# A change to a kernel

A Trainium2 kernel in Tile for eight cores. Each change is traced through the code before it is run; then its result is given, and at the end why.

## The inputs

From the reference program:

~~~python
D_MODEL = 2048
BATCH = 1
SEQ = 256
DEPTH = 1
CHUNK = 64
EPS = 1e-6
M_HEADS = 8
M_QK_DIM = 128
M_V_DIM = D_MODEL // M_HEADS
M_CONV = 4
M_QK = M_HEADS * M_QK_DIM
M_V = M_HEADS * M_V_DIM
A_HEADS = 32
A_KV_HEADS = 4
A_HEAD_DIM = D_MODEL // A_HEADS
A_Q = A_HEADS * A_HEAD_DIM
A_KV = A_KV_HEADS * A_HEAD_DIM
WINDOW = 128
WINDOW_CHUNKS = WINDOW // CHUNK
P_HEADS = 8
P_KEYS = 128
P_EXPERTS = P_KEYS * P_KEYS
P_TOPK = 16
P_QDIM = 256
P_HALF = P_QDIM // 2
P_TOKEN_BLOCK = 128
IN_SPLITS = (M_QK, M_QK, M_V, M_V, M_HEADS, M_HEADS, A_Q, A_KV, A_KV, D_MODEL, D_MODEL)
N_IN = M_QK * 2 + M_V * 2 + M_HEADS * 2 + A_Q + A_KV * 2 + D_MODEL * 2
kernel_name = "hybrid_mlstm_swa_sink_peer_block"
_drawn_inputs = setup_float32
def setup_float32(seed: int = 0) -> dict:
    key = jax.random.key(0)
    ks = jax.random.split(key, 20)
    f32 = jnp.float32
    L = DEPTH
    def nrm(k, shape, scale):
        return jax.random.normal(k, shape, f32) * scale
    return {
        'x': jax.random.normal(ks[0], (BATCH, SEQ, D_MODEL), f32),
        'norm1_w': 1.0 + nrm(ks[1], (L, D_MODEL), 0.02),
        'w_in': nrm(ks[2], (L, D_MODEL, N_IN), D_MODEL ** -0.5),
        'conv_w': nrm(ks[3], (L, M_CONV, 2 * M_QK), M_CONV ** -0.5),
        'b_igate': nrm(ks[4], (L, M_HEADS), 0.1),
        'b_fgate': 3.0 + 3.0 * jax.random.uniform(ks[5], (L, M_HEADS), f32),
        'mlstm_norm_w': 1.0 + nrm(ks[6], (L, M_V_DIM), 0.02),
        'q_norm_w': 1.0 + nrm(ks[7], (L, A_HEAD_DIM), 0.02),
        'k_norm_w': 1.0 + nrm(ks[8], (L, A_HEAD_DIM), 0.02),
        'sinks': nrm(ks[9], (L, A_HEADS), 0.5),
        'w_proj_m': nrm(ks[10], (L, M_V, D_MODEL), M_V ** -0.5),
        'w_proj_a': nrm(ks[11], (L, A_Q, D_MODEL), A_Q ** -0.5),
        'w_out': nrm(ks[12], (L, D_MODEL, D_MODEL), D_MODEL ** -0.5),
        'norm2_w': 1.0 + nrm(ks[13], (L, D_MODEL), 0.02),
        'w_peer_q': nrm(ks[14], (L, D_MODEL, P_HEADS * P_QDIM), D_MODEL ** -0.5),
        'sub_keys': nrm(ks[15], (L, 2, P_KEYS, P_HALF), P_HALF ** -0.5),
        'expert_u': nrm(ks[16], (L, P_EXPERTS, D_MODEL), D_MODEL ** -0.5),
        'expert_v': nrm(ks[17], (L, P_EXPERTS, D_MODEL), P_HEADS ** -0.5),
    }
def setup_float32(seed=0):
    import zlib
    import numpy as np
    out = dict(_drawn_inputs(seed))
    spreads = {}
    factors = {'b_igate': 64.0,
     'mlstm_norm_w': 10.242,
     'q_norm_w': 8.0,
     'k_norm_w': 7.537,
     'sinks': 8.0,
     'norm2_w': 8.895}
    for name, (base, spread) in spreads.items():
        noise = np.random.default_rng([zlib.crc32(name.encode()), seed]).standard_normal(out[name].shape)
        drawn = base * np.exp(spread * noise) if base else spread * noise
        out[name] = __import__('jax').numpy.asarray(drawn.astype(out[name].dtype))
    for name, factor in factors.items():
        out[name] = (out[name] * factor).astype(out[name].dtype)
    return out
def setup_inputs():
    return {k: jnp.asarray(v).astype(jnp.bfloat16) for k, v in setup_float32(0).items()}
~~~

## The kernel

This version passes the check below.

~~~python
from contextlib import ExitStack
from concourse import mybir
import concourse.bass as bass
ACT = mybir.ActivationFunctionType
ALU = mybir.AluOpType
AX = mybir.AxisListType
BF = mybir.dt.bfloat16
HF = mybir.dt.float16
F32 = mybir.dt.float32
U16 = mybir.dt.uint16
GROUPS = [list(range(8))]
EPS = 1e-6
KB = 1024
XS = 1.0 / 64
NL = 56
def input_shard_spec():
    ax = ("core_a", "core_b", "hbm")
    return {
        "expert_u": (None, ax, None),
        "expert_v": (None, ax, None),
        "w_proj_m": (None, None, ax),
        "w_proj_a": (None, None, ax),
        "w_peer_q": (None, None, ax),
        "sinks": (None, ax),
        "b_igate": (None, ax),
        "b_fgate": (None, ax),
    }
def kernel(tc, ins, outs):
    nc = tc.nc
    V, A, PE, PL, SP = nc.vector, nc.scalar, nc.tensor, nc.gpsimd, nc.sync
    out = outs[0]
    es = ExitStack()
    big = es.enter_context(tc.sbuf_pool(name="big", bufs=1))
    cst = es.enter_context(tc.sbuf_pool(name="cst", bufs=1))
    ptr = es.enter_context(tc.psum_pool(name="ptr", bufs=2))
    pmm = es.enter_context(tc.psum_pool(name="pmm", bufs=6))
    def at(shape, dt, kb, name):
        return big.tile(shape, dt, name=name, offset=int(kb * KB))
    cur = {"scr": 16 * KB}
    def scr(shape, dt, name, zone="scr"):
        n = 1
        for d in shape[1:]:
            n *= d
        n *= 4 if dt == F32 else 2
        n = (n + 31) // 32 * 32
        o = cur[zone]
        cur[zone] = o + n
        return big.tile(shape, dt, name=name, offset=o)
    def mm(name="mm", shape=(128, 512), dt=F32):
        return pmm.tile(list(shape), dt, name=name, tag="mm")
    def trt(shape, name="tr", dt=HF):
        return ptr.tile(list(shape), dt, name=name, tag="tr")
    ET = mybir.EngineType
    SYNC = mybir.DependencyInfo(mybir.DependencyClass.Sync, mybir.DependencyReason.DATA)
    def after(inst, dep):
        tc.add_manual_dep(getattr(inst, "ins", inst), getattr(dep, "ins", dep).name, SYNC, reason="load order")
        return inst
    pid = nc.partition_id()
    es.enter_context(tc.manual_schedule(engines={ET.PE, ET.Activation, ET.DVE, ET.SP, ET.Pool}))
    uT = [at([128, 8, 4, 32, 2], BF, 4 * j, f"uT{j}") for j in range(16)]
    us = {}
    wqk = at([128, 16, 256], BF, 64, "wqk")
    wvm = at([128, 16, 256], BF, 72, "wvm")
    wom = at([128, 16, 256], BF, 80, "wom")
    wqa = at([128, 16, 256], BF, 88, "wqa")
    wkv = at([128, 16, 144], BF, 96, "wkv")
    wg = [at([128, 16, 256], BF, 100.5, "wgm"), at([128, 16, 256], BF, 108.5, "wga")]
    xt = at([128, 2, 2048], BF, 128, "xt")
    xnT = at([128, 16, 256], HF, 136, "xnT")
    hall = [at([128, 8, 512], HF, 144, "hmall"), at([128, 8, 512], HF, 152, "haall")]
    wpj = [at([128, 16, 256], BF, 160, "wpm"), at([128, 16, 256], BF, 168.5, "wpa")]
    xown = cst.tile([128, 2, 256], BF, name="xown")
    ident = cst.tile([128, 128], BF, name="ident")
    idh = cst.tile([128, 128], HF, name="idh")
    identf = cst.tile([128, 128], F32, name="identf")
    onesf = cst.tile([128, 128], F32, name="onesf")
    tri = scr([128, 128], F32, "tri")
    io2 = cst.tile([128, 128, 2], HF, name="io2")
    io16 = cst.tile([128, 16], HF, name="io16")
    epst = cst.tile([128, 1], F32, name="epst")
    epsx = cst.tile([128, 1], F32, name="epsx")
    onesb = cst.tile([128, 128], BF, name="onesb")
    onesh = cst.tile([128, 128], HF, name="onesh")
    stg = scr([16, 128], BF, "stg")
    stgb = scr([16, 128], BF, "stgb")
    smol = cst.tile([128, 6], BF, name="smol")
    skn = scr([128, 2, 128], BF, "skn")
    zer = scr([128, 128], BF, "zer")
    V.memset(ident[:], 0.0)
    V.memset(zer[:], 0.0)
    V.memset(stgb[:], 0.0)
    V.memset(epst[:], EPS)
    V.memset(epsx[:], EPS * XS ** 2)
    V.memset(onesf[:], 1.0)
    V.memset(onesb[:], 1.0)
    V.memset(onesh[:], 1.0)
    xin = ins["x"][0].rearrange("(b p) d -> p b d", p=128)
    win = ins["w_in"][0].rearrange("(k p) c -> p k c", p=128)
    kp = lambda ap: ap.rearrange("(k p) c -> p k c", p=128)
    uin = ins["expert_u"][0].rearrange("(j p) d -> p j d", p=128)
    vin = ins["expert_v"][0].rearrange("(j p) d -> p j d", p=128)
    def uload(j, aa=range(4)):
        if j not in us:
            us[j] = at([128, 8, 512], BF, (117, 184.5, 176.5, 117, 184.5, 176.5, 117, 184.5)[j], f"us{j}")
        src = ins["expert_u"][0][256 * j:256 * j + 256, :].rearrange("(g y) (a d) -> a y g d", y=32, a=4)
        return [SP.dma_start(out=us[j][32 * a:32 * a + 32, :, :], in_=src[a]) for a in aa]
    def ut(j, hh=(0, 1)):
        for h in hh:
            V.transpose(out=uT[2 * j + h][:].rearrange("p b g y m -> p g b (y m)").bitcast(F32),
                        in_=us[j][:, 4 * h:4 * h + 4, :].bitcast(F32).rearrange("p g (b x) -> p g b x", x=32))
    SP.dma_start(out=xt[:, 0, :], in_=xin[:, 0, :])
    SP.dma_start(out=xt[:, 1, :], in_=xin[:, 1, :])
    A.preload_act_table_set("natural_log_exp_and_others")
    A.dma_start(out=stg[:], in_=ins["norm1_w"][0].rearrange("(k p) -> k p", p=128))
    A.dma_start(out=stgb[4:12, :], in_=ins["conv_w"][0].rearrange("j (a c) -> j a c", a=2)[:, :, bass.ds(pid * 128, 128)])
    A.dma_start(out=stgb[12:13, 0:64], in_=ins["q_norm_w"][0:1, :])
    A.dma_start(out=stgb[13:14, 0:64], in_=ins["k_norm_w"][0:1, :])
    PL.affine_select(out=ident[:], in_=ident[:], pattern=[[-1, 128]], compare_op=ALU.not_equal, fill=1.0, base=0, channel_multiplier=1)
    PL.dma_start(out=smol[:, 0:1], in_=ins["b_igate"][0].partition_broadcast(128))
    PL.dma_start(out=smol[:, 1:2], in_=ins["b_fgate"][0].partition_broadcast(128))
    PL.dma_start(out=smol[:, 2:6], in_=ins["sinks"][0].partition_broadcast(128))
    n2row = scr([1, 256], BF, "n2row")
    PL.dma_start(out=n2row[:].rearrange("o (a c) -> o a c", a=4), in_=ins["norm2_w"].rearrange("o (a r c) -> o a r c", a=4, r=8)[:, :, bass.ds(pid, 1), :].rearrange("o a r c -> o a (r c)"))
    PL.dma_start(out=stgb[2:4, :], in_=ins["mlstm_norm_w"][0].rearrange("(k p) -> k p", p=128))
    for h in range(2):
        SP.dma_start(out=wqa[:, 8 * h:8 * h + 8, :], in_=win[:, 8 * h:8 * h + 8, bass.ds(pid * 256 + 6160, 256)])
    SP.dma_start(out=wvm[:], in_=win[:, :, bass.ds(pid * 256 + 2048, 256)])
    kvh = pid // 2
    SP.dma_start(out=wkv[:, :, 0:16], in_=win[:, :, 6144:6160])
    SP.dma_start(out=wkv[:, :, 16:80], in_=win[:, :, bass.ds(kvh * 64 + 8208, 64)])
    SP.dma_start(out=wkv[:, :, 80:144], in_=win[:, :, bass.ds(kvh * 64 + 8464, 64)])
    SP.dma_start(out=wqk[:, :, 0:128], in_=win[:, :, bass.ds(pid * 128, 128)])
    SP.dma_start(out=wqk[:, :, 128:256], in_=win[:, :, bass.ds(pid * 128 + 1024, 128)])
    SP.dma_start(out=wom[:], in_=win[:, :, bass.ds(pid * 256 + 4096, 256)])
    SP.dma_start(out=wg[1][:], in_=win[:, :, bass.ds(pid * 256 + 10768, 256)])
    SP.dma_start(out=wg[0][:], in_=win[:, :, bass.ds(pid * 256 + 8720, 256)])
    SP.dma_start(out=skn[:], in_=ins["sub_keys"][0].rearrange("c k h -> k c h"))
    SP.dma_start(out=wpj[1][:], in_=kp(ins["w_proj_a"][0]))
    PL.affine_select(out=tri[:], in_=onesf[:], pattern=[[1, 128]], compare_op=ALU.is_ge, fill=0.0, base=0, channel_multiplier=-1)
    PL.iota(io2[:], pattern=[[1, 128], [0, 2]], base=0, channel_multiplier=0, allow_small_or_imprecise_dtypes=True)
    PL.iota(io16[:], pattern=[[1, 16]], base=0, channel_multiplier=0, allow_small_or_imprecise_dtypes=True)
    dmy = cst.tile([128, 8], F32, name="dmy")
    ss = cst.tile([128, 2, 2], F32, name="ss")
    sst = cst.tile([128, 2], F32, name="sst")
    lg = cst.tile([128, 2], F32, name="lg")
    rs1 = cst.tile([128, 2], F32, name="rs1")
    jnk = [[at([128, 1024], BF, 178.5 + 2 * b, f"jnk{b}") for b in range(2)], [at([128, 1024], BF, 182.5 + 2 * b, f"jnl{b}") for b in range(2)]]
    KG = ((0, 4, 1), (4, 7, 0), (7, 11, 1), (11, 13, 0), (13, 16, 1))
    NW = (30, 2, 3)
    vec = cst.tile([128, 32], F32, name="vec")
    wu = mm("wu")
    def warm(g):
        i0 = sum(NW[:g])
        for i in range(i0, i0 + NW[g]):
            PE.matmul(wu[:, 0:128], lhsT=ident[:], rhs=(ident if i == 0 else zer)[:], start=(i == 0), stop=(i == sum(NW) - 1))
    def xtrans(b):
        for (k0, k1, dv), t in zip(KG, xts):
            for k in range(k0, k1):
                PE.transpose(t[:, k - k0, b * 128:b * 128 + 128], xt[:, b, k * 128:k * 128 + 128], ident[:])
    def xevac(b):
        for (k0, k1, dv), t in zip(KG, xts):
            if dv:
                V.tensor_tensor(out=xnT[:, k0:k1, b * 128:b * 128 + 128], in0=t[:, 0:k1 - k0, b * 128:b * 128 + 128], in1=vec[:, k0:k1].unsqueeze(2).to_broadcast([128, k1 - k0, 128]), op=ALU.mult)
            else:
                for k in range(k0, k1):
                    A.mul(xnT[:, k, b * 128:b * 128 + 128], t[:, k - k0, b * 128:b * 128 + 128], vec[:, k:k + 1])
    warm(0)
    vt = trt([128, 16], "vt", BF)
    PE.transpose(vt[:], stg[:], ident[0:16, 0:16])
    V.tensor_scalar(out=vec[:, 0:16], in0=vt[:], scalar1=XS, scalar2=None, op0=ALU.mult)
    xts = [mm("xtr", (128, 4, 256), BF) for g in KG]
    xtrans(0)
    xevac(0)
    warm(1)
    xtrans(1)
    xevac(1)
    warm(2)
    V.tensor_copy(idh[:], ident[:])
    for b in range(2):
        A.activation(jnk[0][b][:], xt[:, b, 0:1024], ACT.Square, accum_out=ss[:, b, 0:1])
        V.scalar_tensor_tensor(out=jnk[1][b][:], in0=xt[:, b, 1024:2048], scalar=1.0, in1=xt[:, b, 1024:2048], op0=ALU.mult, op1=ALU.mult, accum_out=ss[:, b, 1:2])
    V.tensor_tensor(out=sst[:], in0=ss[:, :, 0], in1=ss[:, :, 1], op=ALU.add)
    A.activation(lg[:], sst[:], ACT.Ln, scale=XS ** 2 / 2048, bias=epsx[:])
    A.activation(rs1[:], lg[:], ACT.Exp, scale=-0.5)
    V.tensor_copy(identf[:], wu[:, 0:128])
    io1 = cst.tile([128, 16, 2], HF, name="io1")
    V.tensor_copy(io1[:], io2[:, bass.ds(pid * 16, 16), :])
    dgx = scr([128, 2, 128], HF, "dgx")
    for b in range(2):
        V.tensor_scalar(out=dgx[:, b, :], in0=idh[:], scalar1=rs1[:, b:b + 1], scalar2=None, op0=ALU.mult)
    epsb = cst.tile([128, 2], F32, name="epsb")
    hrs = cst.tile([128, 2], F32, name="hrs")
    V.tensor_scalar(out=epsb[:], in0=sst[:], scalar1=EPS * XS ** 2 / 2048, scalar2=EPS * EPS * XS ** 2, op0=ALU.mult, op1=ALU.add)
    V.tensor_scalar(out=hrs[:], in0=rs1[:], scalar1=0.5, scalar2=None, op0=ALU.mult)
    rbf = scr([128, 256], F32, "rbf")
    def nat(o, w, lo=0, n=128):
        for k in range(16):
            PE.matmul(o, lhsT=xnT[:, k, lo:lo + n], rhs=w[:, k, :], start=(k == 0), stop=(k == 15))
    def trn(o, w, c0):
        for k in range(16):
            PE.matmul(o, lhsT=w[:, k, c0:c0 + 128], rhs=xnT[:, k, :], start=(k == 0), stop=(k == 15))
    class Exchange:
        def __init__(self, *dsts):
            self.dsts = dsts
            self.cm = tc.collective(replica_groups=GROUPS, shared_outs=list(dsts), sems=len(dsts))
            self.cc = self.cm.__enter__()
            self.n = 0
            self.w = 0
            self.inc = []
        def trig(self, src, pat="R p f -> S p R f", a2a=False):
            i = self.n
            self.n += 1
            kw = {"rearrange": pat} if a2a else {"repeat": pat}
            self.inc.append(self.cc.remote_dma_broadcast_einops(self.dsts[i], src, remote_sem=self.cc.sems[i], **kw))
            return PL.memset(dmy[:], 0.0)
        def wait(self):
            i = self.w
            self.w += 1
            self.cc.wait_inc(self.cc.sems[i], self.inc[i], acquire=[self.dsts[i]])
            if self.w == len(self.dsts):
                self.cm.__exit__(None, None, None)
        def send(self, *a, **k):
            m = self.trig(*a, **k)
            self.wait()
            return m
    yall = [at([128, 8, 256], HF, 128 + 4 * m, f"yall{m}") for m in range(2)]
    xall = [at([128, 8, 256], BF, 56 + 4 * m, f"xall{m}") for m in range(2)]
    ssr = [cst.tile([128, 8, 1], F32, name=f"ssr{b}") for b in range(2)]
    iall = [cst.tile([128, 8, 48], HF, name=f"iall{b}") for b in range(2)]
    ex = Exchange(hall[1][:], hall[0][:], yall[0][:], yall[1][:], xall[0][:], ssr[0][:], xall[1][:], ssr[1][:], iall[0][:], iall[1][:])
    sg = [None, None]
    ggs = [None, None]
    def gate(z, m, mid=None):
        if m == 0:
            ggs[z] = mm("gg")
        gg = ggs[z]
        for k in range(16):
            if k == 6 and mid:
                mid()
            PE.matmul(gg[:, m * 256:m * 256 + 256], lhsT=wg[z][:, k, m * 128:m * 128 + 128], rhs=xnT[:, k, :], start=(k == 0), stop=(k == 15))
        if m == 1:
            s = at([128, 512], F32, 176.5 + 2 * z, f"sg{z}")
            sg[z] = s
    def gatef(z):
        s = sg[z]
        V.tensor_tensor(out=s[:].rearrange("p (m t) -> p m t", m=2), in0=ggs[z][:].rearrange("p (m t) -> p m t", m=2), in1=rbf[:].unsqueeze(1).to_broadcast([128, 2, 256]), op=ALU.mult)
        A.activation(s[:], s[:], ACT.Tanh, scale=0.5)
        V.tensor_scalar(out=s[:], in0=s[:], scalar1=1.0, scalar2=0.5, op0=ALU.add, op1=ALU.mult)
    for b in range(2):
        V.tensor_copy(xown[:, b, :].rearrange("p (a c) -> p a c", a=4), xt[:, b, :].rearrange("p (a r c) -> p a r c", a=4, r=8)[:, :, bass.ds(pid, 1), :].rearrange("p a r c -> p a (r c)"))
    qp = mm("qp")
    for h in range(2):
        for b in range(2):
            for k in range(8 * h, 8 * h + 8):
                PE.matmul(qp[:, b * 256:b * 256 + 256], lhsT=xnT[:, k, b * 128:b * 128 + 128], rhs=wqa[:, k, :], start=(k == 0 and b == 0), stop=(k == 15 and b == 1))
    sq = scr([128, 512], F32, "sq")
    A.activation(sq[:], qp[:], ACT.Square)
    n10 = cst.tile([128, 10], F32, name="n10")
    V.tensor_reduce(out=n10[:, 0:8], in_=sq[:].rearrange("p (a d) -> p a d", d=64), axis=AX.X, op=ALU.add)
    V.scalar_tensor_tensor(out=n10[:, 0:8].rearrange("p (b h) -> p b h", b=2), in0=n10[:, 0:8].rearrange("p (b h) -> p b h", b=2), scalar=1.0 / 64,
                           in1=epsb[:].unsqueeze(2).to_broadcast([128, 2, 4]), op0=ALU.mult, op1=ALU.add)
    A.activation(n10[:, 0:8], n10[:, 0:8], ACT.Ln)
    A.activation(n10[:, 0:8], n10[:, 0:8], ACT.Exp, scale=-0.5)
    qn = scr([128, 8, 64], HF, "qn")
    V.tensor_tensor(out=qn[:], in0=qp[:].rearrange("p (a d) -> p a d", d=64), in1=n10[:, 0:8].unsqueeze(2).to_broadcast([128, 8, 64]), op=ALU.mult)
    vau = scr([128, 2, 257], HF, "vau")
    V.memset(vau[:, :, 256:257], 1.0)
    vp = mm("vp")
    for b in range(2):
        nat(vp[:, b * 256:b * 256 + 256], wvm, b * 128)
    rp1 = trt([128, 256], "rp1", F32)
    PE.matmul(rp1[:], lhsT=onesh[:], rhs=dgx[:].rearrange("p b t -> p (b t)"), start=True, stop=True)
    V.tensor_copy(rbf[:], rp1[:])
    vt2 = trt([128, 20], "vt2", BF)
    PE.transpose(vt2[:, 0:16], stgb[:], ident[0:16, 0:16])
    for m in range(2):
        PE.transpose(vt2[:, 16 + 2 * m:17 + 2 * m], n2row[:].rearrange("o (q m) -> o m q", m=2)[:, m, :], ident[0:1, 0:1])
    V.tensor_copy(vec[:, 18:32], vt2[:, 2:16])
    V.tensor_copy(vec[:, 16:18], vt2[:, 16:20].rearrange("p (m o) -> p m o", o=2)[:, :, 0])
    kqs = cst.tile([64, 1], F32, name="kqs")
    V.scalar_tensor_tensor(out=kqs[:], in0=vec[0:64, 28:29], scalar=0.125, in1=vec[0:64, 29:30], op0=ALU.mult, op1=ALU.mult)
    mln = cst.tile([128, 2], F32, name="mln")
    V.tensor_scalar(out=mln[:], in0=vec[:, 18:20], scalar1=0.5, scalar2=None, op0=ALU.mult)
    cdg = at([128, 8, 128], BF, 176.5, "cdg")
    for j in range(8):
        V.tensor_scalar(out=cdg[:, j, :], in0=ident[:], scalar1=vec[:, 20 + 2 * (j % 4) + j // 4:21 + 2 * (j % 4) + j // 4], scalar2=None, op0=ALU.mult)
    nsk = cst.tile([128, 4], F32, name="nsk")
    V.tensor_scalar(out=nsk[:], in0=smol[:, 2:6], scalar1=-1.0, scalar2=None, op0=ALU.mult)
    kv = mm("kv")
    qt = trt([64, 4, 256], "qt")
    for c0, c1 in ((0, 80), (80, 144)):
        for b in range(2):
            nat(kv[:, b * 144 + c0:b * 144 + c1], wkv[:, :, c0:c1], b * 128)
        if c0 == 0:
            for h in range(4):
                for b in range(2):
                    PE.transpose(qt[:, h, b * 128:b * 128 + 128], qn[:, b * 4 + h, :], idh[:])
    qTa = scr([64, 4, 256], HF, "qTa")
    V.tensor_copy(qTa[:], qt[:])
    for b in range(2):
        A.mul(vau[:, b, 0:256], vp[:, b * 256:b * 256 + 256], rs1[:, b:b + 1])
    kvb = kv[:, 0:288].rearrange("p (b c) -> p b c", b=2)
    j4 = scr([128, 64], BF, "j4")
    for b in range(2):
        A.activation(j4[:], kv[:, b * 144 + 16:b * 144 + 80], ACT.Square, accum_out=n10[:, 8 + b:9 + b])
    gt = cst.tile([128, 2, 2], F32, name="gt")
    gr = cst.tile([128, 2, 2], F32, name="gr")
    for j in (1, 0):
        V.tensor_tensor(out=gr[:, j, :], in0=kvb[:, :, bass.ds(pid + 8 * j, 1)].rearrange("p b c -> p (b c)"), in1=rs1[:], op=ALU.mult)
    for j in (1, 0):
        V.tensor_scalar(out=gt[:, j, :], in0=gr[:, j, :], scalar1=smol[:, j:j + 1], scalar2=None, op0=ALU.add)
    fab = cst.tile([128, 2], F32, name="fab")
    V.scalar_tensor_tensor(out=fab[:], in0=gt[:, 1, :], scalar=-1.0, in1=gt[:, 1, :], op0=ALU.mult, op1=ALU.max)
    V.scalar_tensor_tensor(out=n10[:, 8:10], in0=n10[:, 8:10], scalar=1.0 / 64, in1=epsb[:], op0=ALU.mult, op1=ALU.add)
    A.activation(fab[:], fab[:], ACT.Exp, scale=-1.0)
    A.activation(fab[:], fab[:], ACT.Ln, bias=1.0)
    A.activation(n10[:, 8:10], n10[:, 8:10], ACT.Ln)
    A.activation(n10[:, 8:10], n10[:, 8:10], ACT.Exp, scale=-0.5)
    lf = cst.tile([128, 2], F32, name="lf")
    V.scalar_tensor_tensor(out=lf[:], in0=gt[:, 1, :], scalar=0.0, in1=fab[:], op0=ALU.min, op1=ALU.subtract)
    kn = scr([128, 2, 64], HF, "kn")
    for b in range(2):
        V.tensor_scalar(out=kn[:, b, :], in0=kv[:, b * 144 + 16:b * 144 + 80], scalar1=n10[:, 8 + b:9 + b], scalar2=None, op0=ALU.mult)
    vd = scr([128, 3, 2, 64], HF, "vd")
    for j, b, d0, d1, s0 in ((0, 0, 0, 128, 0), (1, 0, 0, 64, 64), (1, 1, 64, 128, 0), (2, 1, 0, 128, 0)):
        s1 = s0 + d1 - d0
        A.mul(vd[d0:d1, j, :, :], kv[s0:s1, b * 144 + 80:b * 144 + 144].unsqueeze(1).to_broadcast([d1 - d0, 2, 64]), rs1[s0:s1, b:b + 1])
    A.preload_act_table_set("exp_and_others")
    far = mm("far")
    qk = mm("qk")
    trn(qk[:, 0:256], wqk, 0)
    PE.matmul(far[:, 0:1], lhsT=tri[:], rhs=lf[:, 0:1], start=True, stop=True)
    PE.matmul(far[:, 1:2], lhsT=onesf[:], rhs=lf[:, 0:1], start=True, stop=False)
    PE.matmul(far[:, 1:2], lhsT=tri[:], rhs=lf[:, 1:2], start=False, stop=True)
    kt = trt([64, 256], "kt")
    for b in range(2):
        PE.transpose(kt[:, b * 128:b * 128 + 128], kn[:, b, :], idh[:])
    Fs = cst.tile([128, 2], F32, name="Fs")
    V.tensor_copy(Fs[:], far[:, 0:2])
    av = cst.tile([128, 2], F32, name="av")
    V.tensor_tensor(out=av[:], in0=gt[:, 0, :], in1=Fs[:], op=ALU.subtract)
    kTa = scr([64, 256], HF, "kTa")
    V.tensor_scalar(out=kTa[:], in0=kt[:], scalar1=kqs[:], scalar2=None, op0=ALU.mult)
    trn(qk[:, 256:512], wqk, 128)
    for b in range(2):
        PE.transpose(far[0:1, 2 + b * 128:130 + b * 128], av[:, b:b + 1], identf[:])
    cin = scr([128, 2, 259], HF, "cin")
    V.memset(cin[:, :, 0:3], 0.0)
    V.tensor_tensor(out=cin[:, :, 3:259], in0=qk[:].rearrange("p (a t) -> p a t", a=2), in1=rbf[:].unsqueeze(1).to_broadcast([128, 2, 256]), op=ALU.mult)
    Mb = mm("Mb")
    pes = []
    Ls = [mm("Lp") for b in range(2)]
    for b in range(2):
        L = Ls[b][:].rearrange("p (h s) -> p h s", h=4)
        for h in range(4):
            if b == 0:
                PE.matmul(L[:, h, :], lhsT=qTa[:, h, 0:128], rhs=kTa[:, 0:128], start=True, stop=True)
            else:
                PE.matmul(L[0:64, h, :], lhsT=qTa[:, h, 128:192], rhs=kTa[:, 64:192], start=True, stop=True)
                PE.matmul(L[64:128, h, :], lhsT=qTa[:, h, 192:256], rhs=kTa[:, 128:256], start=True, stop=True)
    cv = mm("cv")
    for a in range(2):
        for j in range(4):
            PE.matmul(cv[:, a * 256:a * 256 + 256], lhsT=cdg[:, 4 * a + j, :], rhs=cin[:, a, j:j + 256], start=(j == 0), stop=(j == 3))
    op_ = mm("op")
    nat(op_[:, 0:256], wom, 0)
    for b in range(2):
        L = Ls[b][:].rearrange("p (h s) -> p h s", h=4)
        if b == 0:
            V.memset(L[0:64, :, 64:128], -1e30)
        mx = scr([128, 4], F32, f"mx{b}")
        V.tensor_reduce(out=mx[:], in_=L, axis=AX.X, op=ALU.max)
        V.scalar_tensor_tensor(out=mx[:], in0=mx[:], scalar=-1.0, in1=nsk[:], op0=ALU.mult, op1=ALU.min)
        se = scr([128, 4], F32, f"se{b}")
        V.tensor_tensor(out=se[:], in0=smol[:, 2:6], in1=mx[:], op=ALU.add)
        pe = scr([128, 4, 128], HF, f"pe{b}")
        zz = scr([128, 4], F32, f"zz{b}")
        for h in range(4):
            A.activation(pe[:, h, :], L[:, h, :], ACT.Exp, bias=mx[:, h:h + 1], accum_out=zz[:, h:h + 1])
        A.activation(se[:], se[:], ACT.Exp)
        pes.append((pe, zz, se))
    th = scr([128, 512], F32, "th")
    A.activation(th[:], cv[:], ACT.Tanh, scale=0.5)
    arow = scr([1, 256], F32, "arow")
    V.tensor_copy(arow[:], far[0:1, 2:258])
    mrow = scr([1, 256], F32, "mrow")
    V.tensor_tensor_scan(out=mrow[:], data0=arow[:], data1=arow[:], initial=0.0, op0=ALU.max, op1=ALU.max)
    for b in range(2):
        pe, zz, se = pes[b]
        V.tensor_tensor(out=zz[:], in0=zz[:], in1=se[:], op=ALU.add)
        V.reciprocal(zz[:], zz[:])
        for h in range(4):
            V.tensor_scalar(out=pe[:, h, :], in0=pe[:, h, :], scalar1=zz[:, h:h + 1], scalar2=None, op0=ALU.mult)
    qkT = scr([128, 512], HF, "qkT")
    V.scalar_tensor_tensor(out=qkT[:], in0=th[:], scalar=1.0, in1=cv[:], op0=ALU.add, op1=ALU.mult)
    PE.matmul(Mb[:, 0:256], lhsT=onesf[0:1, :], rhs=mrow[:], start=True, stop=True)
    for b in range(2):
        PE.matmul(Mb[:, 384 + b:385 + b], lhsT=mrow[:, b * 128:b * 128 + 128], rhs=onesf[0:1, 0:1], start=True, stop=True)
    flo = cst.tile([128, 2], F32, name="flo")
    V.scalar_tensor_tensor(out=flo[:], in0=Mb[:, 384:386], scalar=-1.0, in1=Fs[:], op0=ALU.mult, op1=ALU.subtract)
    V.tensor_scalar(out=flo[:], in0=flo[:], scalar1=20.0, scalar2=None, op0=ALU.min)
    A.activation(flo[:], flo[:], ACT.Exp)
    DT = scr([128, 384], F32, "DT")
    A.activation(DT[:, 0:256], Mb[:, 0:256], ACT.Exp, scale=-1.0, bias=av[:, 0:1])
    A.activation(DT[:, 256:384], Mb[:, 128:256], ACT.Exp, scale=-1.0, bias=av[:, 1:2])
    for c in (0, 256):
        PL.affine_select(out=DT[:, c:c + 128], in_=DT[:, c:c + 128], pattern=[[1, 128]], compare_op=ALU.is_ge, fill=0.0, base=0, channel_multiplier=-1)
    nat(op_[:, 256:512], wom, 128)
    hT = [scr([128, 512], HF, "hmT"), scr([128, 512], HF, "haT")]
    pTs = []
    for b in range(2):
        pe = pes[b][0]
        pt = trt([128, 4, 128], "pt")
        for h in range(4):
            PE.transpose(pt[:, h, :], pe[:, h, :], idh[:])
        pT = scr([128, 4, 128], HF, f"pT{b}")
        V.tensor_copy(pT[:], pt[:])
        pTs.append(pT)
    so = scr([128, 512], F32, "so")
    for b in range(2):
        A.activation(so[:, b * 256:b * 256 + 256], op_[:, b * 256:b * 256 + 256], ACT.Tanh, scale=hrs[:, b:b + 1])
    gate(1, 0)
    Sp = mm("Sp")
    PE.matmul(Sp[:, 0:256], lhsT=qkT[:, 256:384], rhs=qkT[:, 0:256], start=True, stop=True)
    PE.matmul(Sp[:, 256:384], lhsT=qkT[:, 384:512], rhs=qkT[:, 128:256], start=True, stop=True)
    PT = scr([128, 384], HF, "PT")
    V.scalar_tensor_tensor(out=PT[:], in0=Sp[:, 0:384], scalar=0.25 * 128 ** -0.5, in1=DT[:], op0=ALU.mult, op1=ALU.mult)
    for b in range(2):
        pT = pTs[b]
        Op = mm("Op")
        O = Op[:].rearrange("p (h t) -> p h t", h=4)
        if b == 0:
            PE.matmul(Op[:], lhsT=vd[:, 0, :, :], rhs=pT[:], start=True, stop=True)
        else:
            PE.matmul(O[:, :, 0:64], lhsT=vd[:, 1, :, :], rhs=pT[:, :, 0:64], start=True, stop=True)
            PE.matmul(O[:, :, 64:128], lhsT=vd[:, 2, :, :], rhs=pT[:, :, 64:128], start=True, stop=True)
        for e in range(2):
            eng = V.tensor_copy if e else A.copy
            eng(hT[1][e * 64:e * 64 + 64, :].rearrange("p (j t) -> p j t", j=2)[:, :, b * 128:b * 128 + 128],
                Op[e * 64:e * 64 + 64, :].rearrange("p (j e t) -> p j e t", j=2, e=2)[:, :, e, :])
    ha_mark = ex.send(hT[1][:])
    A.preload_act_table_set("natural_log_exp_and_others")
    V.tensor_scalar(out=so[:], in0=so[:], scalar1=1.0, scalar2=None, op0=ALU.add)
    hn = scr([128, 512], HF, "hn")
    st4 = cst.tile([128, 2, 4], F32, name="st4")
    nps = [mm("np_") for b in range(2)]
    def outs_m():
        for b in range(2):
            PE.matmul(nps[b][:, 0:257], lhsT=PT[:, b * 128:b * 128 + 128], rhs=vau[:, 0, :], start=True, stop=(b == 0))
            if b == 1:
                PE.matmul(nps[b][:, 0:257], lhsT=PT[:, 256:384], rhs=vau[:, 1, :], start=False, stop=True)
    gate(1, 1, outs_m)
    for b in range(2):
        np_ = nps[b]
        j3 = scr([128, 256], BF, f"j3{b}")
        A.activation(j3[:], np_[:, 0:256], ACT.Square, scale=1.0 / 16, accum_out=st4[:, b, 0:1])
        V.tensor_copy(st4[:, b, 1:2], np_[:, 256:257])
    V.scalar_tensor_tensor(out=st4[:, :, 1:2], in0=st4[:, :, 1:2], scalar=-1.0, in1=st4[:, :, 1:2], op0=ALU.mult, op1=ALU.max)
    V.tensor_tensor(out=st4[:, :, 1:2], in0=st4[:, :, 1:2], in1=flo[:].unsqueeze(2), op=ALU.max)
    V.scalar_tensor_tensor(out=st4[:, :, 2:3], in0=st4[:, :, 1:2], scalar=EPS, in1=st4[:, :, 1:2], op0=ALU.mult, op1=ALU.mult)
    V.scalar_tensor_tensor(out=st4[:, :, 2:3], in0=st4[:, :, 2:3], scalar=1e-18, in1=st4[:, :, 0:1], op0=ALU.max, op1=ALU.add)
    A.activation(st4[:, :, 3:4], st4[:, :, 2:3], ACT.Ln)
    A.activation(st4[:, :, 3:4], st4[:, :, 3:4], ACT.Exp, scale=-0.5)
    for b in range(2):
        V.scalar_tensor_tensor(out=hn[:, b * 256:b * 256 + 256], in0=nps[b][:, 0:256], scalar=st4[:, b, 3:4], in1=so[:, b * 256:b * 256 + 256], op0=ALU.mult, op1=ALU.mult)
    wo = at([128, 16, 256], BF, 64, "wo")
    wpq = at([128, 16, 256], BF, 72, "wpq")
    def woload(a):
        return SP.dma_start(out=wo[:, :, 64 * a:64 * a + 64], in_=kp(ins["w_out"][0])[:, :, bass.ds(pid * 64 + 512 * a, 64)])
    def wpqload(a):
        src = ins["w_peer_q"][0].rearrange("(a r x m) c -> a x r (m c)", a=4, r=8, m=2)
        return SP.dma_start(out=wpq[32 * a:32 * a + 32, :, :].rearrange("x (r m) c -> x r (m c)", m=2), in_=src[a])
    SP.dma_start(out=wpj[0][:], in_=kp(ins["w_proj_m"][0]))
    woload(0)
    woload(1)
    selm = cst.tile([128, 2, 8 * (64 - NL)], BF, name="selm")
    V.memset(selm[:], 0.0)
    for m in range(2):
        V.tensor_copy(selm[:, m, bass.ds(pid * (64 - NL), 64 - NL)].rearrange("p (x m) -> p m x", m=2)[:, m, :], ident[:, 96 + NL // 2:128])
    def mid():
        ht = trt([128, 2, 256], "ht")
        for j in range(2):
            for b in range(2):
                PE.transpose(ht[:, j, b * 128:b * 128 + 128], hn[:, b * 256 + j * 128:b * 256 + j * 128 + 128], idh[:])
        for j in range(2):
            V.tensor_scalar(out=hT[0][:, j * 256:j * 256 + 256], in0=ht[:, j, :], scalar1=mln[:, j:j + 1], scalar2=None, op0=ALU.mult)
    A.preload_act_table_set("exp_and_others")
    gate(0, 0)
    mid()
    hm_mark = ex.send(hT[0][:])
    gatef(1)
    gate(0, 1)
    gatef(0)
    A.preload_act_table_set("natural_log_exp_and_others")
    skT = cst.tile([128, 2, 128], F32, name="skT")
    st_ = trt([128, 2, 128], "st_", BF)
    for c in range(2):
        PE.transpose(st_[:, c, :], skn[:, c, :], ident[:])
    V.tensor_copy(skT[:], st_[:])
    after(woload(2), hm_mark)
    woload(3)
    wpqload(0)
    uload(0, range(1))
    wpqload(1)
    yT = [at([128, 256], HF, 126 + 0.5 * b, f"yT{b}") for b in range(2)]
    yb = [at([128, 512], F32, 180.5, "yb0"), at([128, 512], F32, 182.5, "yb1")]
    mt = lambda ap: ap.rearrange("p (m t) -> p m t", m=2)
    for z in (1, 0):
        for b in range(2):
            zs = [mm("zp", (128, 128)) for m in range(2)]
            for m in range(2):
                for k in range(16):
                    PE.matmul(zs[m][:], lhsT=wpj[z][:, k, m * 128:m * 128 + 128],
                              rhs=hall[z][:, k // 2, (k % 2) * 256 + b * 128:(k % 2) * 256 + b * 128 + 128], start=(k == 0), stop=(k == 15))
                c = slice(b * 256 + m * 128, b * 256 + m * 128 + 128)
                V.tensor_tensor(out=yb[z][:, c], in0=zs[m][:], in1=sg[z][:, m * 256 + b * 128:m * 256 + b * 128 + 128], op=ALU.mult)
                if z == 0:
                    V.tensor_tensor(out=yT[b][:, m * 128:m * 128 + 128], in0=yb[0][:, c], in1=yb[1][:, c], op=ALU.add)
            if z == 0:
                y_mark = ex.send(yT[b][:])
                after(wpqload(2 + b), y_mark)
    vt_ = [None] * 16
    def vload(j):
        vt_[j] = at([128, 2048], BF, 64 + 4 * j, f"v{j}")
        return SP.dma_start(out=vt_[j][:], in_=vin[:, j, :])
    msg = [at([128, 256], BF, 127 + 0.5 * b, f"msg{b}") for b in range(2)]
    sso = [cst.tile([128, 1], F32, name=f"sso{b}") for b in range(2)]
    ssx = cst.tile([128, 2], F32, name="ssx")
    rs2 = cst.tile([128, 2], F32, name="rs2")
    x2s = at([128, 512], BF, 168.5, "x2s")
    x2b = cst.tile([128, 512], BF, name="x2b")
    x2r = cst.tile([128, 2, 256], BF, name="x2r")
    rb = cst.tile([128, 256], BF, name="rb")
    qf = at([128, 512], F32, 170.5, "qf")
    xs = at([128, 16, 256], HF, 136, "xs")
    sc1 = at([128, 256], F32, 125, "sc1")
    xps = [None, None]
    scs = [None, None]
    def stage3(b, m):
        if m == 0:
            xps[b] = mm("xp", (128, 256))
        o = xps[b][:, m * 128:m * 128 + 128]
        PE.matmul(o, lhsT=xown[:, b, :].rearrange("p (q m) -> p m q", m=2)[:, m, :], rhs=ident[:], start=True, stop=False)
        for k in range(16):
            PE.matmul(o, lhsT=wo[:, k, :].rearrange("p (q m) -> p m q", m=2)[:, m, :], rhs=yall[b][:, k // 2, (k % 2) * 128:(k % 2) * 128 + 128], start=False, stop=(k == 15))
    def sendx(b):
        V.tensor_tensor(out=mt(msg[b][:]), in0=mt(xps[b][:]), in1=vec[:, 16:18].unsqueeze(2).to_broadcast([128, 2, 128]), op=ALU.mult)
        return ex.trig(msg[b][:])
    def sumsq2(b, mid=None):
        c = slice(b * 256, b * 256 + 256)
        A.activation(x2s[:, c], xps[b][:], ACT.Square)
        if mid:
            mid()
        sp2 = trt([128, 2], "sp2", F32)
        for m in range(2):
            PE.matmul(sp2[:, 0:1], lhsT=x2s[:, b * 256 + m * 128:b * 256 + m * 128 + 128], rhs=onesb[:, 0:1], start=(m == 0), stop=(m == 1))
        A.copy(sso[b][:], sp2[:, 0:1])
        A.copy(x2b[:, c], xps[b][:])
        return ex.trig(sso[b][:])
    def resid(b):
        xrt = trt([128, 256], "xrt", BF)
        for m in range(2):
            PE.transpose(xrt[:, m * 128:m * 128 + 128], x2b[:, b * 256 + m * 128:b * 256 + m * 128 + 128], ident[:])
        A.copy(x2r[:, b, :].rearrange("p (q m) -> p m q", m=2), mt(xrt[:]))
    qqs = [None, None]
    def query(b, m):
        if m == 0:
            qqs[b] = mm("qq", (128, 256))
        for k in range(16):
            PE.matmul(qqs[b][:, m * 128:m * 128 + 128], lhsT=wpq[:, k, m * 128:m * 128 + 128], rhs=xall[b][:, k // 2, (k % 2) * 128:(k % 2) * 128 + 128], start=(k == 0), stop=(k == 15))
    def queryf(b):
        A.copy(qf[:, b * 256:b * 256 + 256], qqs[b][:])
    dgs = [None, None]
    def scale_a(b):
        V.tensor_reduce(out=ssx[:, b:b + 1], in_=ssr[b][:].rearrange("p r o -> p (r o)"), axis=AX.X, op=ALU.add)
        A.activation(rs2[:, b:b + 1], ssx[:, b:b + 1], ACT.Ln, scale=1.0 / 2048, bias=epst[:])
        A.activation(rs2[:, b:b + 1], rs2[:, b:b + 1], ACT.Exp, scale=-0.5)
    def scale_b(b, mid=None):
        dgs[b] = at([128, 128], BF, 173.5 + 0.5 * b, f"dg{b}")
        V.tensor_scalar(out=dgs[b][:], in0=ident[:], scalar1=rs2[:, b:b + 1], scalar2=None, op0=ALU.mult)
        rp = trt([128, 128], "rp", F32)
        PE.matmul(rp[:], lhsT=onesb[:], rhs=dgs[b][:], start=True, stop=True)
        V.tensor_copy(rb[:, b * 128:b * 128 + 128], rp[:])
        if mid:
            mid()
        for q in range(2):
            V.tensor_tensor(out=xs[:, 8 * q:8 * q + 8, b * 128:b * 128 + 128], in0=xall[b][:, 4 * q:4 * q + 4, :].rearrange("p r (j t) -> p (r j) t", j=2),
                            in1=rb[:, b * 128:b * 128 + 128].unsqueeze(1).to_broadcast([128, 8, 128]), op=ALU.mult)
    def scores(b):
        scs[b] = mm("sc")
        for c in range(2):
            PE.matmul(scs[b][:, c * 128:c * 128 + 128], lhsT=qf[:, b * 256 + c * 128:b * 256 + c * 128 + 128], rhs=skT[:, c, :], start=True, stop=True)
        if b:
            A.copy(sc1[:], scs[1][:, 0:256])
    def metered(f, j, n=2):
        d = f(j)
        d = d if isinstance(d, list) else [d]
        after(d[0], hist[-n])
        hist.append(d[-1])
    stage3(0, 0)
    stage3(0, 1)
    x_mark = sendx(0)
    after(uload(0, range(1, 3))[0], x_mark)
    sumsq2(0, lambda: stage3(1, 0))
    stage3(1, 1)
    x_mark = sendx(1)
    after(uload(0, range(3, 4))[0], x_mark)
    ex.wait()
    x_mark = sumsq2(1, lambda: query(0, 0))
    ex.wait()
    scale_a(0)
    scale_b(0)
    after(uload(1)[0], x_mark)
    hist = [x_mark] * 3
    metered(uload, 2)
    query(0, 1)
    resid(0)
    queryf(0)
    ex.wait()
    ex.wait()
    scale_a(1)
    query(1, 0)
    scale_b(1, lambda: ut(0))
    scores(0)
    query(1, 1)
    queryf(1)
    resid(1)
    v16 = cst.tile([128, 2, 2, 16], F32, name="v16")
    i16 = cst.tile([128, 2, 2, 16], U16, name="i16")
    l16 = cst.tile([128, 2, 2, 16], HF, name="l16")
    bst = cst.tile([128, 2, 16], F32, name="bst")
    pos = cst.tile([128, 2, 16], U16, name="pos")
    pab = cst.tile([128, 2, 2, 16], U16, name="pab")
    pabf = cst.tile([128, 2, 2, 16], HF, name="pabf")
    msg2 = [cst.tile([128, 3, 16], HF, name=f"msg2{b}") for b in range(2)]
    tk = {}
    def topk_a(b):
        s = [(sc1 if b else scs[0])[:, c * 128:c * 128 + 128] for c in range(2)]
        s2 = [at([128, 128], F32, 128 + 0.5 * (2 * b + c), f"s2_{b}{c}") for c in range(2)]
        for c in range(2):
            V.max(v16[:, b, c, 0:8], s[c])
        for c in range(2):
            V.match_replace(s2[c][:], v16[:, b, c, 0:8], s[c], -1e30)
        for c in range(2):
            V.max(v16[:, b, c, 8:16], s2[c][:])
        cd = at([128, 16, 16], F32, 130 + b, f"cd{b}")
        V.tensor_tensor(out=cd[:], in0=v16[:, b, 0, :].unsqueeze(2).to_broadcast([128, 16, 16]), in1=v16[:, b, 1, :].unsqueeze(1).to_broadcast([128, 16, 16]), op=ALU.add)
        cdf = cd[:].rearrange("p a b -> p (a b)")
        tk[b] = (s, s2, cdf)
    def topk_b(b):
        s, s2, cdf = tk[b]
        V.max_index(i16[:, b, 0, 0:8], v16[:, b, 0, 0:8], s[0])
        V.max(bst[:, b, 0:8], cdf)
        V.max_index(i16[:, b, 1, 0:8], v16[:, b, 1, 0:8], s[1])
        cd2 = at([128, 256], F32, 132 + b, f"cd2_{b}")
        V.match_replace(cd2[:], bst[:, b, 0:8], cdf, -1e30)
        V.max_index(i16[:, b, 0, 8:16], v16[:, b, 0, 8:16], s2[0][:])
        V.max(bst[:, b, 8:16], cd2[:])
        V.max_index(i16[:, b, 1, 8:16], v16[:, b, 1, 8:16], s2[1][:])
        V.max_index(pos[:, b, 0:8], bst[:, b, 0:8], cdf)
        V.max_index(pos[:, b, 8:16], bst[:, b, 8:16], cd2[:])
        V.tensor_copy(l16[:, b, :, :], i16[:, b, :, :])
        nm = cst.tile([128, 1], F32, name=f"nm{b}")
        V.scalar_tensor_tensor(out=nm[:], in0=bst[:, b, 0:1], scalar=-1.0, in1=rs2[:, b:b + 1], op0=ALU.mult, op1=ALU.mult)
        ge = cst.tile([128, 16], F32, name=f"ge{b}")
        gz = cst.tile([128, 1], F32, name=f"gz{b}")
        A.activation(ge[:], bst[:, b, :], ACT.Exp, scale=rs2[:, b:b + 1], bias=nm[:], accum_out=gz[:])
        A.preload_act_table_set("gelu_and_others")
        V.tensor_scalar(out=pab[:, b, 0, :], in0=pos[:, b, :], scalar1=4, scalar2=None, op0=ALU.logical_shift_right)
        V.tensor_scalar(out=pab[:, b, 1, :], in0=pos[:, b, :], scalar1=15, scalar2=None, op0=ALU.bitwise_and)
        V.tensor_copy(pabf[:, b, :, :], pab[:, b, :, :])
        eq = at([128, 2, 16, 16], HF, 134 + b, f"eq{b}")
        V.tensor_tensor(out=eq[:], in0=pabf[:, b, :, :].unsqueeze(3).to_broadcast([128, 2, 16, 16]),
                        in1=io16[:].unsqueeze(1).unsqueeze(1).to_broadcast([128, 2, 16, 16]), op=ALU.is_equal)
        V.tensor_tensor(out=eq[:], in0=eq[:], in1=l16[:, b, :, :].unsqueeze(2).to_broadcast([128, 2, 16, 16]), op=ALU.mult)
        with nc.allow_low_precision("integers below 128 are exact in float16"):
            V.tensor_reduce(out=msg2[b][:, 0:2, :], in_=eq[:], axis=AX.X, op=ALU.add)
        V.reciprocal(gz[:], gz[:])
        V.tensor_scalar(out=msg2[b][:, 2, :], in0=ge[:], scalar1=gz[:], scalar2=None, op0=ALU.mult)
        return ex.send(msg2[b][:].rearrange("p q k -> p (q k)"))
    def topk(b):
        topk_a(b)
        topk_b(b)
    GA = at([128, 16, 256], HF, 144, "GA")
    P = [at([128, 16, 128], HF, 152 + 4 * b, f"P{b}") for b in range(2)]
    Gs = [at([128, 16, 128], HF, 160 + 4 * b, f"Gs{b}") for b in range(2)]
    O1 = [at([128, 64, 16, 2], HF, 128 + 4 * b, f"O1_{b}") for b in range(2)]
    idx = [cst.tile([128, 3, 128], HF, name=f"idx{b}") for b in range(2)]
    pend = {}
    def upair(jp, mid=None, t0=0, t1=256, mid2=None):
        if jp not in ups:
            ups[jp] = mm("up")
        for jj in range(2):
            if jj and mid:
                mid()
            for k in range(16):
                if jj and k == 4 and mid2:
                    mid2()
                PE.matmul(ups[jp][:, jj * 256 + t0:jj * 256 + t1], lhsT=uT[2 * jp + jj][:, k // 2, :, :, k % 2].rearrange("p g y -> p (g y)"), rhs=xs[:, k, t0:t1], start=(k == 0), stop=(k == 15))
    ups = {}
    def gelu(jp):
        up = ups[jp]
        A.activation(GA[:, 2 * jp:2 * jp + 2, :].rearrange("p a t -> p (a t)"), up[:], ACT.Gelu)
    irs = {}
    def routea(b):
        irs[b] = cst.tile([128, 3, 8, 16], HF, name=f"ir{b}")
        A.copy(irs[b][:], iall[b][:].rearrange("p r (g k) -> p g r k", k=16))
    def routeb(b):
        ir = irs[b]
        it = trt([128, 3, 128], "it")
        for q in range(3):
            PE.transpose(it[:, q, :], ir[:, q, :, :].rearrange("p r k -> p (r k)"), idh[:])
        A.copy(idx[b][:], it[:])
    def oneh1(b):
        V.tensor_tensor(out=O1[b][:], in0=idx[b][:, 0, :].rearrange("p (a b) -> p a b", b=2).unsqueeze(2).to_broadcast([128, 64, 16, 2]),
                         in1=io1[:].unsqueeze(1).to_broadcast([128, 64, 16, 2]), op=ALU.is_equal)
        gb = idx[b][:, 2, :].rearrange("p (a b) -> p a b", b=2).unsqueeze(2).to_broadcast([128, 64, 16, 2])
        if b:
            for eng, lo, hi in ((V, 0, 32), (PL, 32, 64)):
                eng.tensor_tensor(out=O1[b][:, lo:hi], in0=O1[b][:, lo:hi], in1=gb[:, lo:hi], op=ALU.mult)
        else:
            PL.tensor_tensor(out=O1[b][:], in0=O1[b][:], in1=gb, op=ALU.mult)
    def onehot(g):
        b, t0 = g // 4, (g % 4) * 32
        O2 = at([128, 16, 128, 2], HF, 168.5 + 8 * (g % 3), f"O2_{g}")
        V.tensor_tensor(out=O2[:], in0=idx[b][:, 1, t0:t0 + 32].rearrange("p (a b) -> p a b", b=2).unsqueeze(2).to_broadcast([128, 16, 128, 2]),
                        in1=io2[:].unsqueeze(1).to_broadcast([128, 16, 128, 2]), op=ALU.is_equal)
        pend[g] = O2
    def gmat(g):
        b, t0 = g // 4, (g % 4) * 32
        Gp = mm("Gp")
        for t in range(32):
            PE.matmul(Gp[:, t * 16:t * 16 + 16], lhsT=pend[g][:, t // 2, :, t % 2], rhs=O1[b][:, (t0 + t) // 2, :, t % 2], start=True, stop=True)
        A.copy(Gs[b][:, :, t0:t0 + 32], Gp[:].rearrange("p (t i) -> p i t", i=16))
    def pmul(b, c):
        V.tensor_tensor(out=P[b][:, 4 * c:4 * c + 4, :], in0=Gs[b][:, 4 * c:4 * c + 4, :], in1=GA[:, 4 * c:4 * c + 4, b * 128:b * 128 + 128], op=ALU.mult)
    upair(0, lambda: scores(1), 0, 128)
    metered(uload, 3)
    ut(1)
    metered(uload, 4)
    upair(0, None, 128, 256)
    ut(2)
    metered(vload, 0)
    metered(uload, 5)
    upair(1)
    topk_a(0)
    ut(3)
    gelu(0)
    i_mark = topk_b(0)
    gelu(1)
    upair(2)
    metered(vload, 1)
    after(uload(6)[0], i_mark)
    hist.append(i_mark)
    for j in range(2, 6):
        metered(vload, j, 3)
    ut(4)
    gelu(2)
    upair(3)
    routea(0)
    gelu(3)
    upair(4, lambda: routeb(0))
    ut(5)
    metered(uload, 7)
    for j in range(6, 13):
        metered(vload, j, 3)
    gelu(4)
    oneh1(0)
    onehot(0)
    upair(5)
    gelu(5)
    ut(6)
    gmat(0)
    onehot(1)
    upair(6, lambda: gmat(1))
    gelu(6)
    ut(7)
    for j in range(13, 16):
        metered(vload, j, 2)
    onehot(2)
    onehot(3)
    topk_a(1)
    upair(7, lambda: gmat(2), mid2=lambda: gmat(3))
    for c in range(3):
        pmul(0, c)
    gelu(7)
    fin = at([128, 2, 256], BF, 189.5, "fin")
    fall = at([128, 4, 8, 64], BF, 0, "fall")
    f10 = at([128, 2, 8, 64], BF, 4, "f10")
    f12 = at([128, 8, 64], BF, 6, "f12")
    f13 = at([128, 8, NL], BF, 7, "f13")
    fl = at([128, 8, 8 * (64 - NL)], BF, 8, "fl")
    rcv = {(b, i): at([128, 8, 64], BF, 16 + 4 * b + i, f"rcv{b}{i}") for b in range(2) for i in range(4) if (b, i) != (1, 3)}
    rcv[1, 3] = at([128, 8, NL], BF, 23, "rcv13")
    fxd = [rcv[0, i][:] for i in range(4)] + [fall[:], rcv[1, 0][:], rcv[1, 1][:], f10[:], rcv[1, 2][:], f12[:], rcv[1, 3][:], fl[:], f13[:]]
    odt = out[0].rearrange("(b p) d -> b p d", p=128)
    oar = out[0].rearrange("(b p) (a r c) -> b a p r c", p=128, a=4, r=8)
    def vchunk(b, i, n=64):
        op2 = mm("op2")
        for e in range(16):
            PE.matmul(op2[:, 0:8 * n], lhsT=P[b][:, e, :], rhs=vt_[e][:, i * 512:i * 512 + 512].rearrange("p (r c) -> p r c", r=8)[:, :, 0:n], start=(e == 0), stop=(e == 15))
        vout(b, i, op2, n)
    evs = {}
    def vevac(b, i, op2, n=64):
        evs[b, i] = at([128, 8, n], BF, 184.5 + (b * 4 + i) % 4, f"ev{b}{i}")
        A.copy(evs[b, i][:], op2[:, 0:8 * n].rearrange("p (s c) -> p s c", s=8))
    def vsend(b, i):
        fx.trig(evs[b, i][:], "R p S f -> S p R f", True)
    def vout(b, i, op2, n=64):
        vevac(b, i, op2, n)
        vsend(b, i)
    def evac0(i):
        vevac(0, i, ops[i])
    def vlast():
        n = 64 - NL
        op2 = mm("op2", (128, 8 * n))
        for m in range(2):
            PE.matmul(op2[:], lhsT=x2b[:, 256 + m * 128:256 + m * 128 + 128], rhs=selm[:, m, :], start=(m == 0), stop=False)
        for e in range(16):
            PE.matmul(op2[:], lhsT=P[1][:, e, :], rhs=vt_[e][:, 1536:2048].rearrange("p (r c) -> p r c", r=8)[:, :, NL:64], start=False, stop=(e == 15))
        evl = at([128, 8 * n], BF, 24, "evl")
        A.copy(evl[:], op2[:])
        fx.trig(evl[:])
    ops = []
    def vpart(e):
        for i in range(4):
            PE.matmul(ops[i][:], lhsT=P[0][:, e, :], rhs=vt_[e][:, i * 512:i * 512 + 512], start=(e == 0), stop=(e == 15))
    def vsum(b, i, n=64):
        fx.wait()
        rc = rcv[b, i][:]
        fs = at([128, n], F32, 188.5 + 0.25 * ((b * 4 + i) % 2), f"fs{b}{i}")
        V.tensor_reduce(out=fs[:], in_=rc.rearrange("p r c -> p c r"), axis=AX.X, op=ALU.add)
        V.tensor_tensor(out=fin[:, b, i * 64:i * 64 + n], in0=fs[:], in1=x2r[:, b, i * 64:i * 64 + n], op=ALU.add)
    def fin_send(b, a0, a1):
        fx.trig(fin[:, b, a0 * 64:a1 * 64].rearrange("p (a c) -> p a c", c=64), "R p a c -> S p a R c")
    def emit(b, a0, a1, f):
        fx.wait()
        SP.dma_start(out=odt[b][:, a0 * 512:a1 * 512], in_=f[:].rearrange("p a r c -> p (a r c)") if a1 - a0 > 1 else f[:].rearrange("p r c -> p (r c)"))
    ops += [mm("op2") for i in range(4)]
    for e in range(7):
        vpart(e)
    topk_b(1)
    pmul(0, 3)
    fx = Exchange(*fxd)
    routea(1)
    routeb(1)
    oneh1(1)
    onehot(4)
    for e in range(7, 11):
        vpart(e)
    gmat(4)
    onehot(5)
    vpart(11)
    vpart(12)
    gmat(5)
    onehot(6)
    vpart(13)
    gmat(6)
    onehot(7)
    vpart(14)
    gmat(7)
    for c in range(4):
        pmul(1, c)
    vpart(15)
    for i in range(4):
        evac0(i)
    for i in range(4):
        vsend(0, i)
    for i in range(4):
        vsum(0, i)
    fin_send(0, 0, 4)
    vchunk(1, 0)
    emit(0, 0, 4, fall)
    vsum(1, 0)
    vchunk(1, 1)
    vsum(1, 1)
    fin_send(1, 0, 2)
    vchunk(1, 2)
    emit(1, 0, 2, f10)
    vsum(1, 2)
    fx.trig(fin[:, 1, 128:192])
    vchunk(1, 3, NL)
    emit(1, 2, 3, f12)
    vlast()
    vsum(1, 3, NL)
    fx.wait()
    fx.trig(fin[:, 1, 192:192 + NL])
    fo = at([128, 8 * (64 - NL)], BF, 26, "fo")
    with nc.allow_low_precision("float32 sum rounded once to the output type"):
        V.tensor_reduce(out=fo[:], in_=fl[:].rearrange("p s c -> p c s"), axis=AX.X, op=ALU.add)
    A.dma_start(out=oar[1, 3][:, :, NL:64], in_=fo[:].rearrange("p (r c) -> p r c", r=8))
    fx.wait()
    SP.dma_start(out=oar[1, 3][:, :, 0:NL], in_=f13[:])
    es.close()
~~~

## The check

Each version is built for the chip and then run in the instruction-level simulator with its race detector on. The run must end, and the outputs must be finite and agree with the reference within bounds. A version can fail by a data race, a semaphore race, a deadlock, NaN or inf, wrong values, a read of memory that it has not written, or a refusal by the build. The simulator fills memory that was never written with NaN and refuses most reads of bytes that still belong to an earlier tile. Tile gives a tile its slot at its first write; tiles of one tag take their slots in the order in which the code first writes them, while other ready work may be reordered; a deadlock over slots is found when the kernel is built.

## Change 1, to the kernel above

~~~diff
--- before.py
+++ after.py
@@ -636,14 +636,14 @@
     tk = {}
     def topk_a(b):
         s = [(sc1 if b else scs[0])[:, c * 128:c * 128 + 128] for c in range(2)]
-        s2 = [at([128, 128], F32, 128 + 0.5 * (2 * b + c), f"s2_{b}{c}") for c in range(2)]
+        s2 = [at([128, 128], F32, (126 if b else 128) + 0.5 * c, f"s2_{b}{c}") for c in range(2)]
         for c in range(2):
             V.max(v16[:, b, c, 0:8], s[c])
         for c in range(2):
             V.match_replace(s2[c][:], v16[:, b, c, 0:8], s[c], -1e30)
         for c in range(2):
             V.max(v16[:, b, c, 8:16], s2[c][:])
-        cd = at([128, 16, 16], F32, 130 + b, f"cd{b}")
+        cd = at([128, 16, 16], F32, 127 if b else 130, f"cd{b}")
         V.tensor_tensor(out=cd[:], in0=v16[:, b, 0, :].unsqueeze(2).to_broadcast([128, 16, 16]), in1=v16[:, b, 1, :].unsqueeze(1).to_broadcast([128, 16, 16]), op=ALU.add)
         cdf = cd[:].rearrange("p a b -> p (a b)")
         tk[b] = (s, s2, cdf)
@@ -752,6 +752,7 @@
     metered(vload, 1)
     after(uload(6)[0], i_mark)
     hist.append(i_mark)
+    uload(7)
     for j in range(2, 6):
         metered(vload, j, 3)
     ut(4)
@@ -761,7 +762,6 @@
     gelu(3)
     upair(4, lambda: routeb(0))
     ut(5)
-    metered(uload, 7)
     for j in range(6, 13):
         metered(vload, j, 3)
     gelu(4)
@@ -880,8 +880,8 @@
     vsum(1, 2)
     fx.trig(fin[:, 1, 128:192])
     vchunk(1, 3, NL)
+    vlast()
     emit(1, 2, 3, f12)
-    vlast()
     vsum(1, 3, NL)
     fx.wait()
     fx.trig(fin[:, 1, 192:192 + NL])
~~~

### Trace

1. The diff, in order.
 - Hunk 1a: for b=1, `s2` moves from 129/129.5 to 126/126.5 KiB (512 B each).
 - Hunk 1b: for b=1, `cd` moves from 131 to 127 KiB (1 KiB).
 - Hunk 2: `uload(7)` goes directly after `uload(6)` on SP. It loses its metering, and its entry in `hist` goes too.
 - Hunk 3: `vlast()` goes before `emit(1, 2, 3, f12)`. This touches the `fx` trigger and wait indices, one "mm" PSUM slot and `evl`.

2. Bytes 126 to 128 KiB. Tiles placed there are `yT` (126, 126.5), `msg` (127, 127.5) and `v15`, at 64+60=124 to 128. `sc1` is at 125 to 126 and `us0/3/6` at 117 to 125. The new tiles cover 126–126.5, 126.5–127 and 127–128, so they overlap neither each other nor `sc1`. Do `yT` and `msg` still have readers? Their only reads are the sends `ex.send(yT[b][:])` and `ex.trig(msg[b][:])`. Both precede `query`, whose results feed `scores(1)` and so `sc1`. Each send is a tracked access that must release its source before a new tile takes the bytes. Closed for these two.

3. `v15` is harder. `for j in range(13, 16): metered(vload, j, 2)` stands before `topk_a(1)`, so the code writes `v15` before `s2_10`. Could the new tiles wait for `v15`, whose last readers are `vpart(15)`, `vchunk(1, i)` and `vlast`? That would be a cycle: `vchunk(1, i)` and `vlast` need `P[1]`, hence `topk_b(1)`, hence `s2`.
 A slot is taken at the first write. `v15` needs all of 124–128 free, but `sc1` (125–126) is alive until `V.max_index(i16[:, b, 1, 0:8], v16[:, b, 1, 0:8], s[1])` in `topk_b(1)`. The `v15` load therefore cannot take its bytes when SP reaches it.
 DVE comes independently to `V.match_replace(s2[c][:], ...)`, while 126–127 is unowned, and then to `cd` at 127. These tiles carry different names, so the one-tag order does not bind them to `v15`. They get their slots first, and `v15` follows the releases of `sc1`, `s2` and `cd1`, all inside `topk_b(1)`.

4. Does any work before `topk_b(1)` need `v15`? PE order is `upair(7)` with gmat 2 and 3, then `vpart(0)` to `vpart(6)`, which use v0 to v6. After `topk_b(1)` come vpart 7–10, gmat(4), 11, 12, gmat(5), 13, gmat(6), 14, gmat(7), and only then `vpart(15)`. SP holds nothing after `vload(15)` until the first `emit`. No cycle follows under slot-at-first-write. A builder that reserved overlapping fixed offsets in code order would find one; the printed rules state no such reservation.

5. Effect of leaving 129 and 131: `O1_0` is 128–132 and is read through gmat(3). The old `s2`/`cd` of b=1 had to wait for that; the new ones do not. `cd2_1` (133) and `eq1` (135) are unchanged, and `oneh1(1)` writes 132–136 after them on DVE. `s[0]`/`s[1]` still name `sc1`. Shapes and engines are the same. Closed.

6. Hunk 2. `us7` is at 184.5–192.5, like `us4`, so its first DMA waits for `ut(4)`. SP now parks there ahead of `vload(2)` to `vload(5)`. Does `ut(4)` need any of these? It reads `us4`, loaded by `metered(uload, 4)`, and writes uT8/uT9; it stands on DVE after `topk_b(0)`, whose inputs do not come from v2–v5. `us6` waits for `ut(3)` and `i_mark`, both earlier. No cycle.
 The next owner of 184.5 is `O2_2`, written after `ut(7)` on DVE.

7. `hist` without the `us7` entry: `metered(vload, 6, 3)` takes `hist[-3]`, the v3 load, which exists. Every `after` still points to an earlier instruction. `ut(7)` reads `us7` under its own name, ordered by Tile. Only pacing changes.

8. Hunk 3. Trigger order: rcv0 0–3, fall 4, rcv10 5, rcv11 6, f10 7, rcv12 8, f12 9, rcv13 10, `vlast` 11 (fl), f13 12. `emit` only waits, so `vlast` keeps 11. Waits remain 9 in `emit`, 10 in `vsum(1, 3, NL)`, 11, 12. Each semaphore is separate. `trig` 11 now comes before wait 9 on every core and needs nothing from it: `evl` comes from `P[1]`, `vt_`, `x2b`, `selm`. PE order is unchanged. `fl` is 8–16, `evl` starts at 24, `rcv13` ends before 24. Closed.

9. Weighing: hunks 2 and 3 close fully. The riskiest new access is `match_replace` into `s2` at 126 KiB, inside the span of `v15`. It closes through `sc1` at 125, read in `topk_b(1)`, which keeps `v15` from taking its slot first. The remaining risk is a slot deadlock at build, if fixed offsets were claimed in code order. The forecast is a pass.

Verdict before the run: it passes the check (chance of passing: 66 in 100).

### Result

The version deadlocked.

~~~text
concourse.bass_interp.DeadlockException: Deadlock detected!
Tile v15_1735 (needed by I-1736, InstDMACopy from kernel.py::525) is waiting for a slot of tag 'offset=126976 bytes=4096 bufs=1 align_bytes=32' of pool 'big' (bufs=1); live tiles on the bytes of that tag's free slots: sc1_1043.
If tiles on the same bytes must be live at the same time, give one of them other bytes, for example with offset= or a larger ring window.
Core 0, ins I-1745, InstMatchReplace from kernel.py::643 deadlocked waiting for instruction I-1736, InstDMACopy from kernel.py::525 to start in instruction I-1745
Core 0, ins I-1746, InstMatchReplace from kernel.py::643 deadlocked waiting for instruction I-1736, InstDMACopy from kernel.py::525 to start in instruction I-1746
Core 0, ins I-1746, InstMatchReplace from kernel.py::643 deadlocked waiting for instruction I-1745, InstMatchReplace from kernel.py::643 to start in instruction I-1746
Core 0, ins I-1747, InstMax from kernel.py::645 deadlocked waiting for instruction I-1745, InstMatchReplace from kernel.py::643 to complete in instruction I-1747
Core 0, ins I-1747, InstMax from kernel.py::645 deadlocked waiting for instruction I-1746, InstMatchReplace from kernel.py::643 to start in instruction I-1747
Core 0, ins I-1748, InstMax from kernel.py::645 deadlocked waiting for instruction I-1747, InstMax from kernel.py::645 to start in instruction I-1748
Core 0, ins I-1750, InstTensorTensor from kernel.py::647 deadlocked waiting for instruction I-1747, InstMax from kernel.py::645 to complete in instruction I-1750
Core 0, ins I-1750, InstTensorTensor from kernel.py::647 deadlocked waiting for instruction I-1748, InstMax from kernel.py::645 to complete in instruction I-1750
Core 0, ins I-1750, InstTensorTensor from kernel.py::647 deadlocked waiting for instruction I-1736,
~~~

## Trying a fix

The tile `v15` covers 4096 bytes from 126976, that is 124 to 128 KiB. The message has its load, I-1736, waiting for the live `sc1`, at 125 to 126. `sc1` stays live until the `V.max_index` on `s[1]` in `topk_b(1)`. Hunk 1 put `s2_10`, `s2_11` and `cd1` at 126 to 128, and the code writes them after `vload(15)`. Tile keeps first writes on overlapping offsets in program order whatever the names, so I-1745 and I-1746, the `match_replace` pair, wait for I-1736 to start. That holds DVE before `topk_b(1)`, which must release `sc1`. Step 3 met this cycle but let `s2` go first. The message is cut after the last I-1736. A repair can write the new tiles before `v15`; moving only that load after `topk_a(1)` keeps their new bytes.

~~~diff
--- before.py
+++ after.py
@@ -776,9 +776,10 @@
     gelu(6)
     ut(7)
-    for j in range(13, 16):
+    for j in range(13, 15):
         metered(vload, j, 2)
     onehot(2)
     onehot(3)
     topk_a(1)
+    metered(vload, 15, 2)
     upair(7, lambda: gmat(2), mid2=lambda: gmat(3))
     for c in range(3):
~~~

The writes of `s2_10`, `s2_11` and `cd1` now precede `v15` in code and wait only for `yT` and `msg`, long read. `v15` waits for their last uses and for `sc1`, all in `topk_b(1)`, before which PE runs only `vpart(0)` to `vpart(6)`. SP order and the `hist[-2]` entry, the v13 load, stay the same. Hunk 3 lies behind the first fault and could hide another, though its slots and semaphore indices close. Chance of passing: 87 in 100.

The patched version passed the check.

The patch cures the slot cycle: `v15` already waited for `sc1`, and now also waits for the last reads of `s2_10`, `s2_11` and `cd1`, which come a few DVE instructions later in the same `topk_b(1)`. SP keeps its order. Nothing of the change is given up. The forecast's "PE runs only `vpart(0)` to `vpart(6)`" before `topk_b(1)` is false; `upair(7)` with `gmat(2)` and `gmat(3)` runs there too. Hunks 2 and 3 passed only together with hunk 1, and the patched version was not run on a chip.

## Why change 1 failed

Of tiles placed by offset that overlap, Tile keeps the first writes in program order, each waiting for the last use of the tiles written earlier on its bytes. That rule is settled from the tools' source, and the waits in the message agree with it.

Before the change `s2` for b=1 stood at 129 and `cd` at 131 KiB, so they shared no byte with `v15`, which could wait for `sc1` without holding DVE.

On a chip. The build stops while the instructions are being ordered, so no program exists and nothing reaches a chip.

The trace in hindsight. Step 3 went wrong in "They get their slots first". It took the different names to mean that no order binds the tiles, although the step itself states that the code writes `v15` before `s2_10`. Step 9 said that the new access closes through `sc1`, whereas `sc1` is what holds `v15`; it then named as the remaining risk the slot deadlock by code order that occurred. The printed order, `range(13, 16)` before `topk_a(1)` with overlapping `at` offsets, should have been treated as a binding sequence.

Step 4 searched for work that needs the data of `v15`. It named a builder that would find a cycle, but set it aside as not stated in the printed rules. Its "No cycle follows under slot-at-first-write" is therefore false: the scratch tiles wait for the place of `v15` in the order, not for its data. Step 8 gives `fl` as 8–16; it is 8 × 64 × 2 bytes, 8–9 KiB, with the conclusion unaffected. The first message reports nothing about hunks 2 and 3, and the patched version keeps both and passes.

To carry over. When scratch moves onto the bytes of a fixed-offset tile that the code writes earlier, treat overlapping first writes as ordered by the code, and check whether that earlier tile waits for a buffer whose last use comes, on the same engine or through other waits, after the first write of the scratch.
